# A change to a kernel

A Trainium2 kernel in raw Bass. Each change is traced through the code before it is run; then its result is given, and at the end why.

## The inputs

From the reference program:

~~~python
D_MODEL = 1024
BATCH = 1
SEQ = 1024
DEPTH = 2
DEC_BATCH = 8
DEC_SEQ = 1
PAST_LEN = 2048
PAGE_SIZE = 128
HEAD_DIM = 64
CONV_WIDTH = 256
CONV_K = 3
MLA_HEADS = 8
Q_RANK = 256
KV_RANK = 128
QK_NOPE = 64
QK_ROPE = 32
V_DIM = 64
ROPE_THETA = 10000.0
Q_BLOCK = 128
MLSTM_HEADS = 4
MLSTM_DH = 64
MLSTM_WIDTH = MLSTM_HEADS * MLSTM_DH
MLSTM_CHUNK = 64
MIX_WIDTH = CONV_WIDTH + MLA_HEADS * V_DIM + MLSTM_WIDTH
N_MIX_HEADS = MIX_WIDTH // HEAD_DIM
N_IN = 3 * CONV_WIDTH + Q_RANK + KV_RANK + QK_ROPE + 4 * MLSTM_WIDTH + 2 * MLSTM_HEADS
N_GROUPS = 4
EXPERTS_PER_GROUP = 8
N_EXPERTS = N_GROUPS * EXPERTS_PER_GROUP
TOP_K = 2
D_EXPERT = 256
MOE_BLOCK = 128
D_PLE = 256
DN_ALPHA = (2 * DEPTH) ** 0.25
DN_BETA = (8 * DEPTH) ** -0.25
LN_EPS = 1e-5
RMS_EPS = 1e-6
kernel_name = "hymba_conv_mla_mlstm_hmoe_step"
~~~

The reference program's inputs, by name, type and shape:

~~~text
x_prompt: float32 [1, 1024, 1024]
x_sample: float32 [8, 1, 1024]
cache_ckv: float32 [2, 160, 128, 128]
cache_krope: float32 [2, 160, 128, 32]
state_conv: float32 [2, 8, 2, 256]
state_mlstm_C: float32 [2, 8, 4, 64, 64]
state_mlstm_n: float32 [2, 8, 4, 64]
state_mlstm_m: float32 [2, 8, 4]
page_table: int32 [8, 16]
p_prompt: float32 [2, 1, 1024, 256]
p_sample: float32 [2, 8, 1, 256]
ln0_g: float32 [1024]
ln0_b: float32 [1024]
w_in: float32 [2, 1024, 2216]
conv_w: float32 [2, 3, 256]
q_norm_g: float32 [2, 256]
w_uq: float32 [2, 256, 768]
kv_norm_g: float32 [2, 128]
w_ukv: float32 [2, 128, 1024]
mlstm_gate_b: float32 [2, 8]
mix_norm_g: float32 [2, 1024]
w_out: float32 [2, 1024, 1024]
ln1_g: float32 [2, 1024]
ln1_b: float32 [2, 1024]
w_group: float32 [2, 1024, 4]
b_group: float32 [2, 4]
w_expert: float32 [2, 1024, 32]
b_expert: float32 [2, 32]
e_gate: float32 [2, 32, 1024, 256]
e_up: float32 [2, 32, 1024, 256]
e_down: float32 [2, 32, 256, 1024]
w_pe: float32 [2, 256, 1024]
w_pg: float32 [2, 1024, 1024]
ln2_g: float32 [2, 1024]
ln2_b: float32 [2, 1024]
~~~

## The kernel

This version passes the check below. Parts that the changes do not touch are left out, as marked.

~~~python
from contextlib import ExitStack, nullcontext
import concourse.bass as bass
from concourse import mybir
F32 = mybir.dt.float32
I32 = mybir.dt.int32
ALU = mybir.AluOpType
ACT = mybir.ActivationFunctionType
AX = mybir.AxisListType
ds = bass.ds
P = 128
D = 1024
KC = D // P
SEQ, DECB, PAST = 1024, 8, 2048
DEPTH = 2
TP = SEQ // P
# ... lines 16 to 19 left out
CONVW, QR, KVR, ROPE, NOPE, VD = 256, 256, 128, 32, 64, 64
H, QK = 8, 96
# ... lines 22 to 28 left out
NE, NG, EPG, DE = 32, 4, 8, 256
# ... lines 30 to 37 left out
QUADS = NE * CAP // P
REST = NE * CAP
BLOCKS = 2 * (SEQ + DECB) // (CAP + 1) + 1
XROWS = REST + 2 * (SEQ + DECB) + P
# ... lines 42 to 49 left out
        self.eng, self.sem, self.base, self.steps, self.n = eng, sem, turn * steps, steps, 0
# ... lines 51 to 72 left out
    def sem(self, name):
        s = self.ctx.enter_context(self.nc.semaphore(self.fresh(name)))
        self.sems.append(s.num)
        return s
# ... lines 77 to 104 left out
class PagedCache:
# ... lines 106 to 108 left out
        self.nc, self.ph = ph.nc, ph
# ... lines 110 to 125 left out
    def load(self, eng, d, layer, first, count, phase, sem=None):
        n_phys = d["cache_ckv"].shape[1]
        for p0 in range(first, first + count, 4):
            _, pages = self.nc.values_load_multi_w_load_instructions(self.table[0:1, p0:p0 + 4], engines=[eng.engine], min_val=0, max_val=n_phys - 1)
            for p, page in enumerate(pages, p0):
# ... lines 131 to 140 left out
class FirstPair:
    def __init__(self, ph, place):
# ... lines 143 to 148 left out
        assert D == SEQ == TP * 2 * VD
    def load_qk(self, eng, d, s):
        eng.dma_start(self.qk[0:QK, 2 * s, :], d["QT"][s, :, 0:SEQ]).then_inc(self.qk_loaded[s], 16)
        eng.dma_start(self.qk[0:QK, 2 * s + 1, :], d["KT"][s, :, 0:SEQ]).then_inc(self.qk_loaded[s], 16)
# ... lines 153 to 156 left out
    def load_v(self, eng, d):
        eng.dma_start(self.v[:, :].rearrange("p (b n) -> p b n", b=TP), d["V"][0:SEQ, 0:2 * VD].rearrange("(b p) n -> p b n", p=P)).then_inc(self.v_loaded, 16)
def stream_project_prepare(nc, d, layer, ident, cache, first):
# ... lines 160 to 162 left out
    with Phase(nc) as ph:
# ... lines 164 to 175 left out
        if entry:
            zero = ph.sb("pj_zero", [P, D])
            zero_stored = d["sw"]["zero_stored"]
# ... lines 179 to 181 left out
        wuq = ph.sb("mp_wuq", [P, 2, H * QK])
        wukv = ph.sb("mp_wukv", [P, H, NOPE + VD])
        wuk = ph.sb("mp_wuk", [P, H, NOPE])
# ... lines 185 to 197 left out
        q = ph.sb("mp_q", [P, H, QK])
        qT = ph.sb("mp_qT", [QK, H, P])
        kT = ph.sb("mp_kT", [QK, H, P])
        v = ph.sb("mp_v", [P, H * VD])
# ... lines 202 to 228 left out
        t4 = sm[:, :, :].rearrange("p k (h n) -> p k h n", h=H)
# ... lines 230 to 238 left out
        rows_in = d["sw"]["rows_in"]
# ... lines 240 to 248 left out
        c_stored, k_stored, v_stored, q_stored, y_stored = (ph.sem(n) for n in ("c_stored", "k_stored", "v_stored", "q_stored", "y_stored"))
# ... lines 250 to 264 left out
        with nc.Block() as block:
            @block.sync
            def _(sp):
# ... lines 268 to 283 left out
                else:
                    sp.wait_ge(rows_in, 32 * NT * (layer - 1) + 32)
# ... lines 286 to 303 left out
                for t in range(NT + 1):
# ... lines 305 to 350 left out
                    if is_chunk(u):
                        sp.wait_ge(y_ready, u + 1)
                        sp.dma_start(d["Y"][rows(u), CONVW + H * VD:], y[:, :]).then_inc(y_stored, 16)
                    if t == LAST:
                        sp.wait_ge(z_ready, NZ * LAST + SBANKS)
                        sp.dma_start(d["Z"][PAD + SEQ:PAD + SEQ + DECB], z[0:DECB, LAST % 2, :]).then_inc(z_stored[LAST % 2], 16)
# ... lines 357 to 360 left out
                sp.wait_ge(y_stored, 16 * TP)
# ... lines 362 to 365 left out
            def _(pool):
                if entry:
# ... lines 368 to 370 left out
                    pool.dma_start(d["Z"][0:PAD, 0:C_Q], zero[0:PAD, 0:C_Q]).then_inc(zero_stored, 16)
                    pool.dma_start(d["Y"][SEQ:ROWS], zero[:, :]).then_inc(zero_stored, 16)
                    for r in range(0, XROWS, P):
# ... lines 374 to 376 left out
                        pool.dma_start(d["XR"][r:r + n], zero[0:n, :]).then_inc(zero_stored, 16)
                        if r >= REST:
                            pool.dma_start(d["YR"][r:r + n], zero[0:n, :]).then_inc(zero_stored, 16)
                    pool.wait_ge(zero_stored, 16 * (2 + -(-XROWS // P) + -(-(XROWS - REST) // P)))
                    return
                pool.wait_ge(d["sw"]["last_rows"], 16 * layer)
                for t in range(NT):
# ... lines 384 to 390 left out
                    for k, r in ((0, r1), (1, r2)):
                        pool.indirect_dma_start(r[0:n, :], None, d["YR"], bass.IndirectOffsetOnAxis(ap=row[0:n, k, t:t + 1], axis=0),
                                                bounds_check=XROWS - P - 1, oob_is_err=True).then_inc(rows_in, 16)
            @block.tensor
            def _(pe):
# ... lines 396 to 464 left out
                def keys(u):
                    if u:
                        pe.wait_ge(inter_out, u)
                    for i in range(H // 2):
# ... lines 469 to 575 left out
            def _(dve):
# ... lines 577 to 579 left out
                def sum_and_variance(t):
# ... lines 581 to 583 left out
                    if not entry:
                        dve.wait_ge(rows_in, 32 * NT * (layer - 1) + 32 * (t + 1))
# ... lines 586 to 656 left out
                def latents_out(u):
                    dve.wait_ge(lat_done, u + 1)
                    dve.tensor_copy(cT[:, :, :], f[1][:, 0:3 * P].rearrange("p (c n) -> p c n", c=3)).then_inc(cT_out, 1)
                    if u < LAST:
                        if u:
                            dve.wait_ge(k_stored, 16 * u)
                        dve.tensor_copy(kT[NOPE:QK, :, :], f[1][NOPE:QK, 3 * P:4 * P].unsqueeze(1).broadcast_to([ROPE, H, P])).then_inc(kr_out, 1)
# ... lines 664 to 693 left out
                def rotated(u):
                    dve.wait_ge(q_out, 2 * u + 2)
                    q1, q2 = q[:, :, NOPE:NOPE + HALF], q[:, :, NOPE + HALF:]
                    cosb = trig[:, u:u + 1, 0:HALF].broadcast_to([P, H, HALF])
                    sinb = trig[:, u:u + 1, HALF:].broadcast_to([P, H, HALF])
# ... lines 699 to 719 left out
                def combined(u):
# ... lines 721 to 733 left out
                    if u:
                        dve.wait_ge(y_stored, 16 * u)
# ... lines 736 to 916 left out
PAIRS = H // 2
AT_ORDER = [(7, 0), (6, 1), (5, 2), (4, 3)]
AT_AHEAD = 3
AT_ORDERS = [AT_ORDER[::-1] if j % 2 == 0 else AT_ORDER for j in range(PAIRS)]
AT_UNITS = [(j, s, qb) for j in range(PAIRS) for turn in AT_ORDERS[j] for s in range(2) for qb in turn]
class TurnedGroups:
    def __init__(self):
        self.of_unit = {}
        count = [0, 0]
        for n, (_, s, qb) in enumerate(AT_UNITS):
# ... lines 927 to 930 left out
def attention(nc, d, layer, ident, cache, sample, first):
    units, turned = AT_UNITS, TurnedGroups()
    finished = lambda n: 0 <= n < len(units) and units[n][1] == 1
    order = {n: i for i, n in enumerate(n for n in range(len(units)) if finished(n))}
    with Phase(nc) as ph:
        qk = [first.qk, ph.sb("at_qk", [P, 4, SEQ])]
        v = [first.v, ph.sb("at_v", [P, TP * 2 * VD])]
# ... lines 938 to 945 left out
        y = ph.sb("at_y", [P, 2, TP, 2 * VD])
        sc = [ph.ps(f"at_s{i}", [P, SEQ]) for i in range(2)] + [ph.ps("at_s2", [P, 512])]
        tp = [ph.ps(f"at_tp{i}", [P, 4, P]) for i in range(2)]
        op = ph.ps("at_o", [P, 4, P])
        mask_loaded, loaded, y_stored = ph.sem("mask_loaded"), ph.sem2("loaded"), ph.sem2("y_stored")
# ... lines 951 to 958 left out
        cwr = ph.sb("cv_wr", [P, 3, CONVW])
        cch2 = ph.sb("cv_cch", [P, 2, 3, 2 * CONVW])
        cb2 = ph.sb("cv_b", [P, 2, CONVW])
        u = ph.sb("cv_u", [P, 3, CONVW])
        yc2 = ph.sb("cv_y", [P, 2, CONVW])
        cv_w, cv_state = d["sw"]["cv_w"], d["sw"]["cv_state"]
        cv_in, cv_out = ([d["sw"][f"{n}{s}"] for s in range(2)] for n in ("cv_in", "cv_out"))
        cv = ph.sem("cv")
        with nc.Block() as block:
            @block.sync
            def _(sp):
                def load_pair(j):
                    for s in range(2):
                        sp.dma_start(queries(j, s), d["QT"][2 * j + s, :, 0:SEQ]).then_inc(loaded[j % 2], 16)
                        sp.dma_start(keys(j, s), d["KT"][2 * j + s, :, 0:SEQ]).then_inc(loaded[j % 2], 16)
                    sp.dma_start(values(j), d["V"][0:SEQ, 2 * j * VD:(2 * j + 2) * VD].rearrange("(b p) n -> p b n", p=P)).then_inc(loaded[j % 2], 16)
# ... lines 975 to 1043 left out
            def _(dve):
# ... lines 1045 to 1062 left out
                def normalised(n):
                    j, _, qb = units[n]
                    if qb == AT_ORDERS[j][0][0] and j >= 2:
                        dve.wait_ge(y_stored[j % 2], 16 * (j // 2))
                    dve.wait_ge(y_turned, order[n] // 2 * 2 + 2)
                    dve.tensor_tensor(y[:, j % 2, qb, :].rearrange("p (s n) -> p s n", s=2), op[:, 2 + order[n] % 2, :].rearrange("p (s n) -> p s n", s=2),
                                      inv[:, n // 4 % 2, small(n), :].unsqueeze(2).broadcast_to([P, 2, VD]), ALU.mult).then_inc(y_ready, 1)
# ... lines 1070 to 1072 left out
                    if n < len(units):
                        copies(n)
                        dve.wait_ge(p_ready, n + 1)
                        st.did(dve.reciprocal(inv[:, n // 4 % 2, small(n), units[n][1]:units[n][1] + 1], total[:, n % 4:n % 4 + 1]))
                        st.wait()
                    if n + AT_AHEAD < len(units):
                        maximum(n + AT_AHEAD)
                    if n % 4 == 1 and n > 4:
                        normalised(n - 3)
                        normalised(n - 2)
            @block.scalar
            def _(act):
                def exponentials(n):
                    _, s, qb = units[n]
                    k = n % 4
                    act.wait_ge(mx_ready, n + 1)
                    act.activation(probs[small(n)][s][:, 0:qb + 1, :].rearrange("p b n -> p (b n)"), scores_of(n)[:, 0:(qb + 1) * P], ACT.Exp,
                                   bias=nmx[:, k:k + 1], scale=SCALE, accum_out=total[:, k:k + 1]).then_inc(p_ready, 1)
                def copies(n):
                    for e, k, blocks in turned.of_unit[n]:
                        if e == 1:
                            act.wait_ge(tp_done[1], k + 1)
                            act.activation(pT[small(n)][units[n][1]][:, blocks[0]:blocks[-1] + 1, :],
                                           tp[1][:, blocks[0] % 4:blocks[-1] % 4 + 1, :], ACT.Copy).then_inc(copied[1], 1)
                def output_out(n):
                    act.wait_ge(o_done, order[n] + 1)
                    act.activation(oT[:, order[n] % 2, :], op[:, order[n] % 2, :], ACT.Copy).then_inc(oT_ready, 1)
# ... lines 1100 to 1106 stand in the diff
                    if n < len(units):
                        copies(n)
                    if n + AT_AHEAD < len(units):
                        exponentials(n + AT_AHEAD)
                    if finished(n - 1):
                        output_out(n - 1)
                    if n % 16 == 2 and n > 2:
# ... lines 1114 to 1120 stand in the diff
                OUT_ALL = (8 * TP + 16, 8 * TP)
                st = Steps(pool, cv, 0, 0)
                s0 = PAD + SEQ
                def load(t):
                    s = t % 2
                    for k in range(3):
                        pool.dma_start(cch2[:, s, k, :], d["Z"][ds(t * P + k, P), C_CC:C_CC + 2 * CONVW]).then_inc(cv_in[s], 16)
                    pool.dma_start(cb2[:, s, :], d["Z"][ds(PAD + t * P, P), C_CB:C_CB + CONVW]).then_inc(cv_in[s], 16)
                def load_samples():
                    pool.dma_start(cch2[0:DECB, 0, 2, :], d["Z"][s0:s0 + DECB, C_CC:C_CC + 2 * CONVW]).then_inc(cv_in[0], 16)
                    pool.dma_start(cb2[0:DECB, 0, :], d["Z"][s0:s0 + DECB, C_CB:C_CB + CONVW]).then_inc(cv_in[0], 16)
                def gated(s, n):
                    cch, cb, yc = cch2[:, s], cb2[:, s, :], yc2[:, s, :]
                    for k in range(3):
                        st.did(pool.tensor_tensor(yc[0:n, :] if k == 0 else cch[0:n, k, 0:CONVW], u[0:n, k, :], cwr[0:n, k, :], ALU.mult))
                    for k in range(1, 3):
                        st.wait()
                        st.did(pool.tensor_tensor(yc[0:n, :], yc[0:n, :], cch[0:n, k, 0:CONVW], ALU.add))
                    st.wait()
                    st.did(pool.tensor_tensor(yc[0:n, :], yc[0:n, :], cb[0:n, :], ALU.mult))
                    st.wait()
                pool.dma_start(cwr[:, :, :].rearrange("p k n -> p (k n)"),
                               d["conv_w"].rearrange("l k n -> l (k n)")[ds(layer, 1), :].broadcast_to([P, 3 * CONVW])).then_inc(cv_w, 16)
                load(0)
                sample.clear(pool)
                pool.wait_ge(cv_w, 16 * (layer + 1))
                for t in range(TP):
# ... lines 1148 to 1153 left out
                    for k in range(3):
                        st.did(pool.tensor_tensor(u[:, k, :], cch2[:, s, k, 0:CONVW], cch2[:, s, k, CONVW:], ALU.mult))
# ... lines 1156 to 1159 left out
                    pool.dma_start(d["Y"][rows(t), 0:CONVW], yc2[:, s, :]).then_inc(cv_out[s], 16)
                pool.dma_start(of_layer(d["conv_p"], layer), u[P - 2:P, 2, :]).then_inc(cv_state, 16)
                pool.dma_start(u[0:DECB, 0:2, :], of_layer(d["state_conv"], layer)).then_inc(cv_in[0], 16)
                pool.wait_ge(cv_in[0], IN_ALL[0] * (layer + 1))
                st.did(pool.tensor_tensor(u[0:DECB, 2, :], cch2[0:DECB, 0, 2, 0:CONVW], cch2[0:DECB, 0, 2, CONVW:], ALU.mult))
# ... lines 1165 to 1167 left out
                pool.dma_start(d["Y"][SEQ:SEQ + DECB, 0:CONVW], yc2[0:DECB, 0, :]).then_inc(cv_out[0], 16)
                pool.dma_start(of_layer(d["conv_s"], layer), u[0:DECB, 1:3, :]).then_inc(cv_state, 16)
                cache.load(pool, d, layer, DECB * PAGES - cache.LATE, cache.LATE, 1, d["sw"]["late_pages"])
                for s in range(2):
                    pool.wait_ge(cv_out[s], OUT_ALL[s] * (layer + 1))
                pool.wait_ge(cv_state, 32 * (layer + 1))
BHN, VG, VR = DECB * NH, 4, DH // 4
G_Q, G_K, G_N, G_I, G_F, G_M, G_BI, G_BF, G_ALL = 0, 64, 128, 192, 193, 194, 195, 196, 197
class StepInputs:
# ... lines 1177 to 1183 left out
    def load(self, eng, d, layer):
        z = d["Z"][PAD + SEQ:PAD + SEQ + DECB]
# ... lines 1186 to 1223 left out
class OutputInputs:
# ... lines 1225 to 1235 left out
    def load_y(self, eng, d, t):
        eng.dma_start(self.y[:, t % 2, :], d["Y"][rows(t)]).then_inc(self.y_loaded[t % 2], 16)
# ... lines 1238 to 1243 left out
class SampleInputs:
    def __init__(self, ph):
        self.wukv = ph.sb("sa_wukv", [P, H, NOPE + VD])
        self.qTs = ph.sb("sa_qT", [QK, H, DECB])
# ... lines 1248 to 1261 left out
    def load(self, eng, d, layer):
        eng.dma_start(self.wukv[:, :, :].rearrange("p h n -> p (h n)"), of_layer(d["w_ukv"], layer)).then_inc(self.loaded, 16)
        eng.dma_start(self.qTs[:, :, :], d["QT"][:, :, SEQ:SEQ + DECB].rearrange("h p n -> p h n")).then_inc(self.loaded, 16)
        eng.dma_start(self.krn[:, :], of_layer(d["krope_all"], layer)[SEQ:SEQ + DECB]).then_inc(self.loaded, 16)
        eng.wait_ge(self.cleared, 5)
        eng.dma_start(self.cn[0:DECB, :], of_layer(d["ckv_all"], layer)[SEQ:SEQ + DECB]).then_inc(self.loaded, 16)
        for j in range(4):
            for g in range(2):
                b = 4 * g + j
                eng.dma_start(self.own[32 * j:32 * j + H, g, :], d["c_own"][:, b * H:(b + 1) * H].rearrange("k h -> h k"), allow_slow_non_contiguous=True).then_inc(self.loaded, 16)
# ... lines 1272 to 1274 left out
def sample_attention(nc, d, layer, ident, cache, step, sample, out, first):
    BH = DECB * H
    wukv, qTs, cn, krn, own = sample.wukv, sample.qTs, sample.cn, sample.krn, sample.own
    qlat, qrd, krnT = sample.qlat, sample.qrd, sample.krnT
    NCH = PAGES + 1
    place = {r: n for n, r in enumerate(SA_ROUNDS)}
    with Phase(nc) as ph:
        S = ph.sb("sa_S", [P, 2, SK])
        wukT = ph.sb("sa_wukT", [NOPE, H, P])
        wuv = ph.sb("sa_wuv", [P, H, VD])
        cnT = ph.sb("sa_cnT", [P, DECB])
        cT = first.qk[:, :, :].rearrange("p a n -> p (a n)").rearrange("p (s j c n) -> p s j c n", s=2, j=4, c=4)
        krT = ph.sb("sa_krT", [P, 2, 4, P])
        pT = ph.sb("sa_pT", [P, NCH, P])
        mxp = ph.sb("sa_mxp", [P, 2, 5])
        mx = ph.sb("sa_mx", [P, 2])
        nmx = ph.sb("sa_nmx", [P, 2])
        total = ph.sb("sa_total", [P, 2])
        inv = ph.sb("sa_inv", [P, 2])
        on = ph.sb("sa_on", [P, 2, KVR])
        ol = ph.sb("sa_ol", [P, H, DECB])
        att = ph.sb("sa_att", [DECB, H * VD])
        hsq = ph.sb("sa_hsq", [P, D])
        hss = ph.sb("sa_hss", [P, 16])
        hsd = ph.sb("sa_hsd", [P, 16])
        y0 = out.y[:, 0, :].rearrange("p (h n) -> p h n", h=16)
        tpb = [ph.ps(f"sa_tp{i}", [P, 4, P]) for i in range(4)]
        ktp = ph.ps("sa_ktp", [P, 4, P])
        scp = [ph.ps(f"sa_sc{i}", [P, 512]) for i in range(2)]
        misc = ph.ps("sa_misc", [P, 512])
        prep, q_ready, tp_done, out_dve, out_act = (ph.sem(n) for n in ("prep", "q_ready", "tp_done", "out_dve", "out_act"))
        sc_done, S_ready, steps, mx_ready, p_ready = (ph.sem(n) for n in ("sc_done", "S_ready", "steps", "mx_ready", "p_ready"))
# ... lines 1307 to 1322 stand in the diff
            @block.tensor
            def _(pe):
                def turned(r):
                    kind, i = SA_ROUNDS[r]
                    g, n = divmod(i, 4)
                    for j in range(4):
                        if r:
                            pe.wait_ge((out_dve, out_act)[j % 2], (3 if j % 2 == 0 else 2) * (r - 1) + j // 2 + 1)
                        for c in range(4):
                            if kind == "T":
                                src = cache.ckv((4 * g + j) * PAGES + 4 * n + c)
                            else:
                                src = S[:, i, (4 * j + c) * P:(4 * j + c + 1) * P]
                            last = pe.transpose(tpb[j][:, c, :], src, ident[:, :])
                        last.then_inc(tp_done, 1)
                    if r:
                        pe.wait_ge(out_dve, 3 * r)
                    if kind == "T":
                        for j in range(4):
                            first = (4 * g + j) * PAGES + 4 * n
                            last = pe.transpose(ktp[:, j, :], cache.kr(first, 4), ident[:, :])
                    else:
                        pe.wait_ge(S_padded, 1)
                        last = pe.transpose(ktp[:, 0, :], S[:, i, PAST:PAST + P], ident[:, :])
                    last.then_inc(tp_done, 1)
                def scores(i):
                    g, n = divmod(i, 4)
# ... lines 1350 to 1377 left out
                for h in range(H):
# ... lines 1379 to 1382 left out
                for h in range(H):
# ... lines 1384 to 1387 left out
                pe.wait_ge(d["sw"]["late_pages"], 32 * cache.LATE * (layer + 1))
# ... lines 1389 to 1414 left out
                for h in range(H):
                    last = pe.matmul(misc[0:DECB, h * VD:(h + 1) * VD], ol[:, h, :], wuv[:, h, :], start=True, stop=True)
                last.then_inc(att_done, 1)
            @block.vector
            def _(dve):
# ... lines 1420 to 1454 left out
                for g in range(4):
                    st.did(dve.tensor_copy(qrd[32 * g:32 * g + 32, :, g, 0:H], qTs[NOPE:QK, :, :].rearrange("p h b -> p b h")))
# ... lines 1457 to 1465 left out
                st.did(dve.tensor_copy(qlat[:, :, 0:H], misc[:, 64:64 + BH].rearrange("p (h b) -> p b h", h=H)))
# ... lines 1467 to 1497 left out
                dve.tensor_copy(ol[:, :, :].rearrange("p h (g j) -> p h g j", g=2),
                                tpb[0][:, 0:2, :].rearrange("p g (j h) -> p h g j", h=32)[:, 0:H]).then_inc(ol_ready, 1)
                dve.wait_ge(att_done, 1)
                dve.tensor_copy(att[:, :], misc[0:DECB, 0:H * VD]).then_inc(att_ready, 1)
# ... lines 1502 to 1542 left out
NR = NG + NE
# ... lines 1544 to 1548 left out
SLOTS = 5
XSLOTS = 4
def first_quad(e):
    return UNITS * e * UNIT // P
# ... lines 1553 to 1556 left out
def rest_turns(eng, used):
    with eng.Fori(0, -(-BLOCKS // SLOTS)) as r:
        with eng.If(SLOTS * r < used):
            for i in range(SLOTS):
                with eng.If(SLOTS * r + i < used):
                    yield SLOTS * r + i
def mix_route_experts(nc, d, layer, ident, step, out):
# ... lines 1564 to 1566 left out
    with Phase(nc) as ph:
# ... lines 1568 to 1580 left out
        idx = ph.sb("ro_idx", [P, NE])
        idxm = ph.sb("ro_idxm", [P, EPG])
        valid = ph.sb("ro_valid", [P, NT])
        before = ph.sb("ro_before", [P, P])
# ... lines 1585 to 1595 left out
        big = ph.sb("ro_big", [P, NT, NE])
        OH = ph.sb("ro_OH", [P, 2, NT, NE])
        OS = ph.sb("ro_OS", [P, NT, NE])
        pre = ph.sb("ro_pre", [P, NT, NE])
        rank = ph.sb("ro_rank", [P, NT, NE])
        cnt = ph.sb("ro_cnt", [P, NE])
        cnti = ph.sb("ro_cnti", [P, NE], I32)
        nb = ph.sb("ro_nb", [P, NE])
        one = ph.sb("ro_one", [P, NE])
        incl = ph.sb("ro_incl", [P, NE])
        start = ph.sb("ro_start", [P, NE])
        bincl = ph.sb("ro_bincl", [P, NE])
        bstart = ph.sb("ro_bstart", [P, NE])
        tx = ph.sb("ro_tx", [P, NE])
        ty = ph.sb("ro_ty", [P, NE])
# ... lines 1611 to 1634 left out
        wgu = [place.at(f"ex_wgu{s}", o, [P, 2, KC, DE]) for s, o in enumerate(slot_at)]
        wd = [place.at(f"ex_wd{s}", o + WGU_B, [P, 2, D]) for s, o in enumerate(slot_at)]
        xe = h1[:, 0:XSLOTS, :]
        xT = place.at("ex_xT", R_HT + SLOT_B, [P, 2, KC, P])
        sil = place.at("ex_sil", R_HT + SLOT_B + 2 * ROW_B, [P, 2, DE])
        he = place.at("ex_h", R_HT + SLOT_B + 2 * ROW_B + 2048, [P, 2, DE])
        heT = place.at("ex_hT", R_WPG, [P, 2, 2, P])
        ye = place.at("ex_y", R_WPG + 2048 + SLOT_B, [P, 2, D])
        assert slot_at[1] + SLOT_B <= R_END
        assert R_HT + SLOT_B + 2 * ROW_B + 4096 <= R_WPG and R_WPG + 2048 + SLOT_B + 2 * ROW_B <= slot_at[4]
        bank = [ph.ps(f"op_bank{i}", [P, 512]) for i in range(8)]
        four = lambda i: bank[i][:, :].rearrange("p (c n) -> p c n", c=4)
        pair = lambda i: bank[i][:, :].rearrange("p (c n) -> p c n", c=2)
        typ, tph = (four(0), four(1)), (four(4), four(5))
        op, lp, lb = (bank[2], bank[3]), bank[6], bank[7]
        gpair = ((bank[4], bank[5]), (bank[0], bank[1]))
        ptp = bank[7][:, 0:2 * P].rearrange("p (c n) -> p c n", c=2)
        msp = bank[7]
        tpe, gu, htp, yp = (four(0), four(1)), (pair(2), pair(3)), (bank[4], bank[5]), (bank[6], bank[7])
        htp = [b[:, 0:2 * P].rearrange("p (c n) -> p c n", c=2) for b in htp]
        c_loaded, r_loaded, wpg_loaded, p_loaded = ph.sem("c_loaded"), ph.sem("r_loaded"), ph.sem("wpg_loaded"), ph.sem2("p_loaded")
        x_loaded, base_stored = ph.sem2("x_loaded"), ph.sem2("base_stored")
        steps, sq_done, ms_ready, sd_done = (ph.sem(n) for n in ("steps", "sq_done", "ms_ready", "sd_done"))
        y_ready, ty_done, ty_dve, ty_act, o_done = (ph.sem(n) for n in ("y_ready", "ty_done", "ty_dve", "ty_act", "o_done"))
        x_ready, var_ready, xd_done, h1_ready = (ph.sem(n) for n in ("x_ready", "var_ready", "xd_done", "h1_ready"))
        th_done, th_dve, th_act, l_done, fold_steps, lT_ready, lb_done, l_ready = (
            ph.sem(n) for n in ("th_done", "th_dve", "th_act", "l_done", "fold_steps", "lT_ready", "lb_done", "l_ready"))
        pt_done, pT_ready, g_done, e_done = (ph.sem(n) for n in ("pt_done", "pT_ready", "g_done", "e_done"))
        sig_done, mul_done, base_ready = (ph.sem(n) for n in ("sig_done", "mul_done", "base_ready"))
        r_steps, r_act, r_pe, r_ready = (ph.sem(n) for n in ("r_steps", "r_act", "r_pe", "r_ready"))
# ... lines 1665 to 1671 stand in the diff
        y_dve, rest_ended, last_rows = ph.sem("y_dve"), ph.sem("rest_ended"), d["sw"]["last_rows"]
        rest_free, rest_in, rest_tp, rest_xT, rest_gu, rest_sil, rest_h = (
            ph.sem(n) for n in ("rest_free", "rest_in", "rest_tp", "rest_xT", "rest_gu", "rest_sil", "rest_h"))
        rest_ht, rest_hT, rest_y, rest_out, rest_stored = (ph.sem(n) for n in ("rest_ht", "rest_hT", "rest_y", "rest_out", "rest_stored"))
        scattered = d["sw"]["scattered"]
        SCATTERS = 16 * 2 * NT
        TOTAL = 2
        CONSTS = 16 * 7
        assert QUADS * P == REST and QUADS >= XSLOTS and QUADS % 2 == 0
        with nc.Block() as block:
            @block.sync
            def _(sp):
# ... lines 1684 to 1689 stand in the diff
                    sp.dma_start(buf, src).then_inc(r_loaded, 16)
                load_x(1)
                for t in range(NT - 2):
                    sp.wait_ge(ty_done, 2 * (t + 1))
                    if t + 2 == NT - 1:
                        sp.wait_ge(s_out, 64)
                    out.load_y(sp, d, t + 2)
                    if t:
                        sp.wait_ge(x_ready, 2 * t)
                    load_x(t + 2)
                    if t == SAMPLE_PARTS:
                        sp.wait_ge(s_ready, 1)
                        sp.dma_start(d["Y"][SEQ:SEQ + DECB, CONVW + H * VD:].rearrange("b (q n) -> b q n", n=VR), ysm[:, :]).then_inc(s_out, 16)
                        sp.dma_start(of_layer(d["C_s"], layer).rearrange("r (g m) -> (r g) m", g=VG), step.C[:, :, :].rearrange("p v n -> p (v n)")).then_inc(s_out, 16)
                        sp.dma_start(of_layer(d["n_s"], layer), n1[0:P:VG, :]).then_inc(s_out, 16)
                        sp.dma_start(of_layer(d["m_s"], layer).rearrange("(r o) -> r o", o=1), msc[0:P:VG, 10:11]).then_inc(s_out, 16)
                    if t == 2:
                        for buf, src in ((wpe[:, :, :].rearrange("p k n -> p (k n)"), of_layer(d["w_pe"], layer).rearrange("(p k) n -> p (k n)", k=2)),
                                         (idx[:, :], d["c_idx"]), (valid[:, :], d["c_valid"]), (before[:, :], d["c_before"]), (part[:, :], d["c_part"])):
                            sp.dma_start(buf, src).then_inc(r_loaded, 16)
                        out.load_weights(sp, d, layer, wpg, "w_pg", wpg_loaded)
                def load_rows(q):
# ... lines 1712 to 1720 stand in the diff
                sp.wait_ge(h1_ready, NT)
                for e in range(2):
                    load_gate_up(e)
                    load_down(e)
                sp.wait_ge(r_ready, 2)
                sp.dma_start(tab[:, :].rearrange("o (b n) -> o b n", n=4), tabp[:, :]).then_inc(tab_loaded, 16)
                sp.wait_ge(scattered, SCATTERS * (layer + 1))
                for q in range(XSLOTS):
                    sp.wait_ge(base_ready, q + 1)
                    load_rows(q)
                sp.wait_ge(g_done, 2 * 6)
                load_gate_up(2)
                load_down(2)
                sp.wait_ge(e_done, NT)
                load_gate_up(3)
                load_down(3)
                for s in range(2):
                    sp.wait_ge(base_stored[s], 16 * (NT // 2 + 1 - s))
                load_gate_up(4)
                load_down(4)
                todo = [(last_quad(e - SLOTS) + 0.5, 0, load_gate_up, e) for e in range(SLOTS, NE)]
                todo += [(last_quad(e - SLOTS) + 1.5, 1, load_down, e) for e in range(SLOTS, NE)]
                todo += [(q - XSLOTS - 0.5, 2, load_rows, q) for q in range(XSLOTS, QUADS)]
                for _, kind, load, n in sorted(todo, key=lambda a: a[0:2]):
                    if kind == 0:
                        sp.wait_ge(gu_done, last_quad(n - SLOTS) + 1)
                    elif kind == 1:
                        sp.wait_ge(y_all_done, last_quad(n - SLOTS) + 1)
# ... lines 1749 to 1753 left out
                for b in rest_turns(sp, used):
                    e = sp.value_load(tab[0:1, ds(4 * b, 1)], min_val=0, max_val=NE - 1)
# ... lines 1756 to 1758 left out
                    for n, w in enumerate(("e_gate", "e_up")):
                        sp.dma_start(wgu[0][:, n].rearrange("p k n -> p (k n)"),
# ... lines 1761 to 1764 left out
            def _(pool):
                pool.wait_ge(dx_ready, 1)
                for t in range(NT):
                    m = P if t < TP else DECB
                    for k in range(2):
                        pool.indirect_dma_start(d["XR"], bass.IndirectOffsetOnAxis(ap=dx[0:m, k, t:t + 1], axis=0),
                                                h1[0:m, t, :], None, bounds_check=XROWS - P - 1, oob_is_err=True).then_inc(scattered, 16)
            @block.tensor
            def _(pe):
# ... lines 1774 to 1907 left out
                first_gate(1, range(0, KC // 2))
                logits_turned(NT - 2)
                logits(NT - 1)
                first_gate(1, range(KC // 2, KC))
                logits_turned(NT - 1)
                for t in range(NT):
                    if t == TP:
                        rows_turned(0)
                    if t:
                        gates(t)
                    else:
                        pe.wait_ge(l_ready, NT)
                        p_turned(0)
                    if t == 1:
                        pe.wait_ge(r_ready, 2)
                    if t + 1 < NT:
                        p_turned(t + 1)
                    embeddings(t)
                    if t == 0:
                        pe.wait_ge(r_ready, 1)
                        pe.wait_ge(pT_ready, 2)
                        pe.matmul(bank[6][:, 0:NT * NE], ones[:, :], OS[:, :, :].rearrange("p t e -> p (t e)"), start=True, stop=True)
                        pe.matmul(bank[7][:, 0:NT * NE], before[:, :], OS[:, :, :].rearrange("p t e -> p (t e)"), start=True, stop=True).then_inc(r_pe, 1)
                def units(q):
                    for j, e in enumerate(experts_of(q)):
                        yield slice(j * UNIT, (j + 1) * UNIT), e % SLOTS
                def gate_up(q):
# ... lines 1935 to 1944 stand in the diff
                    last.then_inc(gu_done, 1)
                def hidden_turned(q):
                    pe.wait_ge(h_ready, q + 1)
                    if q == 0:
                        pe.wait_ge(sig_done, 2 * NT)
                    for c in range(2):
                        last = pe.transpose(htp[q % 2][:, c, :], he[:, q % 2, c::2], ident[:, :])
                    last.then_inc(ht_done, 1)
                def down(q):
                    if q:
                        pe.wait_ge(y_dve, 2 * q)
                    pe.wait_ge(hT_ready, q + 1)
                    for e in range(NE):
                        if first_quad(e) == q:
                            pe.wait_ge(wd_in[e % SLOTS], 16 * (e // SLOTS + 1))
                    for n in range(2):
                        for c in range(2):
                            for part, s in units(q):
                                last = pe.matmul(yp[n][part, :], heT[:, q % 2, c, part], wd[s][:, c, n * 512:(n + 1) * 512], start=(c == 0), stop=(c == 1),
                                                 skip_group_check=True)
                        if n == 0:
                            last.then_inc(y_done, 1)
                    last.then_inc(y_all_done, 1)
                for q in range(QUADS):
                    gate_up(q)
                    if q + 1 < QUADS:
                        rows_turned(q + 1)
# ... lines 1972 to 1978 left out
                for b in rest_turns(pe, used):
# ... lines 1980 to 1984 left out
                    for c in range(KC):
                        last = pe.matmul(gu[0], xT[:, 0, c, :], wgu[0][:, :, c, :], start=(c == 0), stop=(c == KC - 1))
# ... lines 1987 to 1999 left out
            def _(act):
# ... lines 2001 to 2081 left out
                def stored_rows(q):
                    act.wait_ge(y_dve, 2 * q + 2)
                    act.dma_start(d["YR"][rows(q)], ye[:, q % 2, :]).then_inc(stored[q % 2] if q < QUADS - 1 else last_rows, 16)
# ... lines 2085 to 2105 left out
            def _(dve):
# ... lines 2107 to 2289 left out
                for k in range(2):
                    q.did(TT(OH[:, k], OH[:, k], bt(valid[:, :], NE), ALU.mult))
# ... lines 2292 to 2328 left out
                for t in range(1, NT):
                    q.wait()
                    q.did(TT(pre[:, t, :], tot[:, (t - 1) * NE:t * NE], pre[:, t - 1, :], ALU.add))
                q.wait()
                do(TT(cnt[:, :], tot[:, (NT - 1) * NE:NT * NE], pre[:, NT - 1, :], ALU.add))
                do(TT(rank[:, :, :].rearrange("p t e -> p (t e)"), bef[:, 0:NT * NE], pre[:, :, :].rearrange("p t e -> p (t e)"), ALU.add))
# ... lines 2335 to 2346 left out
                do(TT(big[:, :, :], big[:, :, :], ty[:, :].unsqueeze(1).broadcast_to([P, NT, NE]), ALU.mult))
                do(TT(rank[:, :, :], rank[:, :, :], tx[:, :].unsqueeze(1).broadcast_to([P, NT, NE]), ALU.add))
# ... lines 2349 to 2362 left out
                do(dve.tensor_copy(tabf[:, 2:3], bincl[:, NE - 1:NE]))
# ... lines 2364 to 2405 left out
def combine_last(nc, d, layer, ident):
    w_tok, row = d["sb_weight"], d["sb_row"]
    with Phase(nc) as ph:
# ... lines 2409 to 2423 left out
        loaded, gathered = ([ph.sem(f"{n}{t}") for t in range(NT)] for n in ("loaded", "rows_in"))
# ... lines 2425 to 2428 left out
        with nc.Block() as block:
# ... lines 2430 to 2442 left out
            def _(pool):
                pool.wait_ge(d["sw"]["last_rows"], 16 * LAYERS)
# ... lines 2445 to 2493 left out
                for t in range(NT):
                    sum_and_variance(t)
                    if t:
                        gain(t - 1)
                    scale(t)
                gain(NT - 1)
            @block.scalar
            def _(act):
                for t in range(NT):
                    for k in range(2):
                        act.activation(diag[:, k, t, :], ident[:, :], ACT.Copy, scale=w_tok[:, k, t:t + 1]).then_inc(diag_ready, 1)
                for t in range(NT):
                    k = t % 2
                    act.wait_ge(var_ready, t + 1)
                    act.activation(sd[:, k:k + 1], ve[:, k:k + 1], ACT.Sqrt).then_inc(sqrt_done, 1)
                    act.wait_ge(scale_ready, t + 1)
                    if t >= 4:
                        act.wait_ge(stored[t % 4], 16 * (t // 4))
                    act.activation(o[:, t % 4, :], acc[t % 4][:, :], ACT.Identity, bias=shift[:, k:k + 1], scale=rs[:, k:k + 1]).then_inc(scaled, 1)
def decoder_trunk(nc, d):
    Phase.made.clear()
    for name, shape in (("Z", (PAD + ROWS, N_IN)), ("XR", (XROWS, D)), ("YR", (XROWS, D)),
                        ("Y", (ROWS, D)), ("QT", (H, QK, ROWS)), ("KT", (H, QK, ROWS)), ("V", (ROWS, H * VD)),
                        ("BASE", (ROWS, D)), ("DECAY", (NH, P))):
        d[name] = nc.dram_tensor(f"scratch_{name}", shape, F32, kind="Internal").ap()
    with ExitStack() as ctx:
        ident = ctx.enter_context(nc.sbuf_tensor("ident", [P, P], F32))
# ... lines 2521 to 2527 stand in the diff
                @block.sync
                def _(sp):
                    sp.dma_start(ident[:, :], d["c_ident"]).then_inc(got, 16)
                    sp.wait_ge(got, 16)
        for layer in range(LAYERS):
            with Phase(nc) as samples:
                step = StepInputs(samples)
                out = OutputInputs(nc, samples)
                with Phase(nc) as prompt:
                    cache = PagedCache(prompt)
                    first = FirstPair(prompt, out.place)
                    stream_project_prepare(nc, d, layer, ident, cache, first)
                    cache.grow()
                    sample = SampleInputs(prompt)
                    attention(nc, d, layer, ident, cache, sample, first)
                    sample_attention(nc, d, layer, ident, cache, step, sample, out, first)
                mix_route_experts(nc, d, layer, ident, step, out)
        combine_last(nc, d, LAYERS - 1, ident)
LAYERS = DEPTH
def constants():
    import numpy as np
    inv = (np.float32(10000.0) ** (-np.arange(HALF, dtype=np.float32) / np.float32(HALF))).astype(np.float32)
    pos = np.concatenate([np.arange(SEQ), np.full(P, PAST)]).astype(np.float32)
    ang = (pos[:, None] * inv).astype(np.float32)
    q, k = np.arange(P)[:, None], np.arange(P)[None, :]
    return {
        "c_ident": np.eye(P, dtype=np.float32),
# ... lines 2555 to 2557 left out
        "c_own": np.repeat(np.where(np.eye(DECB) > 0, 0.0, NEG).astype(np.float32), H, 1),
        "c_rep": np.repeat(np.eye(DECB * NH, dtype=np.float32), 4, 1),
        "c_idx": np.tile(np.arange(NE, dtype=np.float32), (P, 1)),
        "c_valid": (np.arange(NT)[None, :] * P + q < SEQ + DECB).astype(np.float32),
# ... lines 2562 to 2565 left out
OUTS = [("y_all", (ROWS, D)), ("ckv_all", (DEPTH, ROWS, KVR)), ("krope_all", (DEPTH, ROWS, ROPE)),
        ("conv_p", (DEPTH, 2, CONVW)), ("C_p", (DEPTH, NH, DH, DH)), ("n_p", (DEPTH, NH, DH)), ("m_p", (DEPTH, NH)),
        ("conv_s", (DEPTH, DECB, 2, CONVW)), ("C_s", (DEPTH, DECB * NH, DH * DH)), ("n_s", (DEPTH, DECB * NH, DH)),
        ("m_s", (DEPTH, DECB * NH))]
PLAIN = ["cache_ckv", "cache_krope", "state_conv", "state_mlstm_C", "state_mlstm_n", "state_mlstm_m", "page_table",
         "ln0_g", "ln0_b", "w_in", "conv_w", "q_norm_g", "w_uq", "kv_norm_g", "w_ukv", "mlstm_gate_b", "mix_norm_g",
         "w_out", "ln1_g", "ln1_b", "e_gate", "e_up", "e_down", "w_pe", "w_pg", "ln2_g", "ln2_b"]
def laid_out(inputs):
    import numpy as np
    a = {n: np.ascontiguousarray(inputs[n]) for n in PLAIN}
    rest = ROWS - SEQ - DECB
# ... lines 2577 to 2585 left out
def kernel(**inputs):
# ... lines 2587 to 2597 left out
    y, ckv, kr, dec = o["y_all"], o["ckv_all"], o["krope_all"], SEQ + DECB
    return (y[None, :SEQ], y[SEQ:dec, None], ckv[:, None, :SEQ], kr[:, None, :SEQ], o["conv_p"][:, None],
            o["C_p"][:, None], o["n_p"][:, None], o["m_p"][:, None],
            ckv[:, SEQ:dec, None], kr[:, SEQ:dec, None], o["conv_s"],
            o["C_s"].reshape(DEPTH, DECB, NH, DH, DH), o["n_s"].reshape(DEPTH, DECB, NH, DH),
            o["m_s"].reshape(DEPTH, DECB, NH))
~~~

## The check

Each version is built for the chip and then run in the instruction-level simulator with its race detector on. The run must end, and the outputs must be finite and agree with the reference within bounds. A version can fail by a data race, a semaphore race, a deadlock, NaN or inf, wrong values, a read of memory that it has not written, or a refusal by the build. The simulator fills memory that was never written with NaN and refuses most reads of bytes that still belong to an earlier tile. The race detector takes semaphore waits and drains, with what follows from them, as order. Queue order serves between TensorE's matmuls and transposes, except in the row-tile case below; on another engine it does not order a compute instruction's write after an earlier compute instruction's read, whatever the distance. It also counts as data races, when nothing orders them, two engines on one PSUM bank and 32-partition quadrant, reads included; two matmuls from different row tiles of one tiling mode into one bank and quadrant; and two Pool instructions in which different Q7 cores both read or both write the same 16 partitions, the cores being counted from each operand's start partition. A wait on an engine's compute instruction covers its earlier compute instructions. Most reads of SBUF or PSUM bytes last written under another tensor's name are refused, padding included.

## Change 1, to the kernel above

~~~diff
--- before.py
+++ after.py
@@ -1100,7 +1100,7 @@
                 def pair_stored(j):
                     act.wait_ge(y_ready, 8 * (j + 1))
                     act.dma_start(d["Y"][0:SEQ, CONVW + 2 * j * VD:CONVW + (2 * j + 2) * VD].rearrange("(b p) n -> p b n", p=P),
-                                  y[:, j % 2]).then_inc(y_stored[j % 2], 16)
+                                  y[:, j % 2]).then_inc(y_stored[j % 2] if j < PAIRS - 1 else d["sw"]["last_pair"], 16)
                 for n in range(AT_AHEAD):
                     exponentials(n)
                 for n in range(len(units) + 2):
@@ -1114,7 +1114,7 @@
                         pair_stored(n // 16 - 1)
                 pair_stored(PAIRS - 1)
                 for s in range(2):
-                    act.wait_ge(y_stored[s], 16 * PAIRS // 2)
+                    act.wait_ge(y_stored[s], 16 * (PAIRS // 2 - s))
             @block.gpsimd
             def _(pool):
                 IN_ALL = (32 * TP + 48, 32 * TP)
@@ -1307,16 +1307,16 @@
         o_done, on_ready, oT_done, ol_ready = (ph.sem(n) for n in ("o_done", "on_ready", "oT_done", "ol_ready"))
         S_padded = ph.sem("S_padded")
         hsq_done, hms_ready, hsd_done, hy_ready = (ph.sem(n) for n in ("hsq_done", "hms_ready", "hsd_done", "hy_ready"))
-        att_done, att_ready, out_done = (ph.sem(n) for n in ("att_done", "att_ready", "out_done"))
+        att_done, att_ready = ph.sem("att_done"), ph.sem("att_ready")
         assert nc.sbuf_base <= out.free_below, (nc.sbuf_base, out.free_below)
         with nc.Block() as block:
             @block.sync
             def _(sp):
                 step.load(sp, d, layer)
+                sp.wait_ge(d["sw"]["last_pair"], 16 * (layer + 1))
                 out.load_first(sp, d, layer)
                 sp.wait_ge(att_ready, 1)
-                sp.dma_start(d["Y"][SEQ:SEQ + DECB, CONVW:CONVW + H * VD], att[:, :]).then_inc(out_done, 16)
-                sp.wait_ge(out_done, 16)
+                sp.dma_start(d["Y"][SEQ:SEQ + DECB, CONVW:CONVW + H * VD], att[:, :]).then_inc(d["sw"]["sample_heads"], 16)
             @block.gpsimd
             def _(pool):
                 pool.memset(S[:, :, PAST + DECB:], 0.0).then_inc(S_padded, 1)
@@ -1665,7 +1665,7 @@
         s_steps, s_acts, s_rep, s_ready, s_out = (ph.sem(n) for n in ("s_steps", "s_acts", "s_rep", "s_ready", "s_out"))
         tab_loaded, dx_ready = ph.sem("tab_loaded"), ph.sem("dx_ready")
         x_in = [ph.sem(f"x_in{i}") for i in range(XSLOTS)]
-        gu_in, wd_in = ([ph.sem(f"{n}{i}") for i in range(SLOTS)] for n in ("gu_in", "wd_in"))
+        gu_in, gu_rest_in, wd_in = ([ph.sem(f"{n}{i}") for i in range(SLOTS)] for n in ("gu_in", "gu_rest_in", "wd_in"))
         stored = ph.sem2("stored")
         y_all_done, tp_done, xT_dve, gu_done = (ph.sem(n) for n in ("y_all_done", "tp_done", "xT_dve", "gu_done"))
         sil_done, h_ready, ht_done, hT_ready, y_done = (ph.sem(n) for n in ("sil_done", "h_ready", "ht_done", "hT_ready", "y_done"))
@@ -1684,6 +1684,7 @@
                 def load_x(t):
                     sp.dma_start(h1[:, t, :], d["y_all"][rows(t)]).then_inc(x_loaded[t % 2], 16)
                 load_x(0)
+                sp.wait_ge(d["sw"]["sample_heads"], 16 * (layer + 1))
                 sp.dma_start(b1[:, :], row_of_layer(d["ln1_b"], layer)).then_inc(c_loaded, 16)
                 for buf, src in ((rb[:, :], row_of_layer(d["b_route"], layer)),
                                  (wr[:, :, :].rearrange("p k n -> p (k n)"), of_layer(d["w_route"], layer).rearrange("(p k) n -> p (k n)", k=KC))):
@@ -1712,9 +1713,10 @@
                     sp.dma_start(xe[:, q % XSLOTS, :], d["XR"][rows(q)]).then_inc(x_in[q % XSLOTS], 16)
                 def load_gate_up(e, src=None, done=None):
                     s = e % SLOTS
-                    for n, w in enumerate(("e_gate", "e_up")):
-                        sp.dma_start(wgu[s][:, n].rearrange("p k n -> p (k n)"),
-                                     d[w][layer, e].rearrange("(p k) n -> p (k n)", k=KC)).then_inc(gu_in[s], 16)
+                    for c in range(0, KC, KC // 2):
+                        for n, w in enumerate(("e_gate", "e_up")):
+                            sp.dma_start(wgu[s][:, n, c:c + KC // 2], d[w][layer, e].rearrange("(p k) n -> p k n", k=KC)[:, c:c + KC // 2]).then_inc(
+                                (gu_in if c == 0 else gu_rest_in)[s], 16)
                 def load_down(e):
                     s = e % SLOTS
                     sp.dma_start(wd[s][:, :].rearrange("p k n -> p (k n)"), d["e_down"][layer, e].rearrange("(p k) n -> p (k n)", k=2)).then_inc(wd_in[s], 16)
@@ -1935,10 +1937,11 @@
                     pe.wait_ge(xT_dve, 2 * q + 2)
                     if q < 2:
                         pe.wait_ge(mul_done, TP + q)
-                    for e in range(NE):
-                        if first_quad(e) == q:
-                            pe.wait_ge(gu_in[e % SLOTS], 32 * (e // SLOTS + 1))
                     for c in range(KC):
+                        if c % (KC // 2) == 0:
+                            for e in range(NE):
+                                if first_quad(e) == q:
+                                    pe.wait_ge((gu_in if c == 0 else gu_rest_in)[e % SLOTS], 32 * (e // SLOTS + 1))
                         for part, s in units(q):
                             last = pe.matmul(gu[q % 2][part], xT[:, q % 2, c, part], wgu[s][:, :, c, :], start=(c == 0), stop=(c == KC - 1),
                                              skip_group_check=True)
@@ -2521,7 +2524,7 @@
         d["sb_weight"] = ctx.enter_context(nc.sbuf_tensor("route_weight", [P, 2, NT], F32))
         d["sb_row"] = ctx.enter_context(nc.sbuf_tensor("route_row", [P, 2, NT], mybir.dt.uint32))
         d["sw"] = {n: ctx.enter_context(nc.semaphore(f"sw_{n}")) for n in
-                   ("zero_stored", "cv_w", "cv_in0", "cv_in1", "cv_out0", "cv_out1", "cv_state", "late_pages", "scattered", "rows_in", "last_rows")}
+                   ("zero_stored", "cv_w", "cv_in0", "cv_in1", "cv_out0", "cv_out1", "cv_state", "late_pages", "scattered", "rows_in", "last_rows", "last_pair", "sample_heads")}
         with Phase(nc) as ph:
             got = ph.sem("ident_loaded")
             with nc.Block() as block:
~~~

### Trace

1. The hunks in order.
- Attention, `pair_stored`: the increment of the store of `y[:, j % 2]` (`at_y`) moves to `d["sw"]["last_pair"]` for j = 3.
- Attention, end of ScalarE stream: the final waits become `16 * (PAIRS // 2 - s)`.
- `sample_attention`: `out_done` goes. SP waits on `last_pair` before `out.load_first`, and the store of `att` increments `sample_heads` with no wait after it.
- `mix_route_experts`: five new semaphores `gu_rest_in`. SP waits on `sample_heads` after `load_x(0)`.
- `load_gate_up`: two DMAs of [P, 8·256] become four of [P, 4, 256], on `gu_in` (c = 0) and `gu_rest_in` (c = 4).
- `gate_up` on TensorE: the waits move into the `c` loop at c = 0 and c = 4.
- `decoder_trunk`: two more names in `d["sw"]`.

2. Counts on `y_stored`. PAIRS = 4. Stores j = 0 and j = 2 give `y_stored[0]` 32; j = 1 gives `y_stored[1]` 16; j = 3 gives `last_pair` 16. The final waits are 16·(2−0) = 32 and 16·(2−1) = 16, both reachable. `dve.wait_ge(y_stored[j % 2], 16 * (j // 2))` asks 16 at j = 2 and 16 at j = 3, met by j = 0 and j = 1. No wait in the printed code needs the old second increment of `y_stored[1]`. This closes on the arithmetic.

3. The `last_pair` semaphore. Layer 0 brings 16, layer 1 brings 32, and `sp.wait_ge(d["sw"]["last_pair"], 16 * (layer + 1))` asks 16 and 32. It is entered in the outer `ExitStack`, not in a Phase, so the `sems` list of the attention Phase does not hold it. Could two increments satisfy one wait? Layer 1's store comes long after SP passed layer 0's wait, with whole phases between. Can the wait block for ever? The store waits only on `y_ready >= 32`; 64 units hold 32 finished ones, each normalised once. It closes.

4. Does the store in flight read bytes that `sample_attention` overwrites? The source is `at_y[:, 1]`, 8·128·4 = 4096 bytes. Both Phases open at the same base, inside `prompt` after `SampleInputs`. Before `at_y` come `at_qk` 4·1024·4 = 16384 and `at_v` 4096, in all 20480, then tensors in lines 938 to 945, which are left out. The second half of `at_y` therefore starts at 20480 + L + 4096 = 24576 + L.
The other side: `sa_S` is at least 2·2176·4 = 17408, since it is read to PAST+P; `sa_wukT` 4096 (21504); `sa_wuv` 2048 (23552); `sa_cnT` 32 (23584); `sa_krT` 4096 (27680); `sa_pT` 17·512 = 8704 (36384); the small five 72 (36456); `sa_on` 1024 (37480); `sa_ol` 256 (37736); `sa_att` 2048 (39784); `sa_hsq` 4096 (43880); two of 64 (44008).
Overlap needs L below 19432. The names used but not printed include `probs` and `pT`, two sizes by two streams each; with 8 and 4 blocks of 512 bytes they make 12288 each, 24576 together. Their shapes are not shown, but the use `[:, 0:qb + 1, :]` with qb up to 7 for each of two streams demands 8 blocks in the larger ones and 4 in the smaller. That puts L at 24576 or more and `at_y[:, 1]` at 49152 or more, above 44008, provided those buffers are in lines 938 to 945. The sample Phase's own tensors then miss it.

5. What else is written there in that Phase? `out` sits at a fixed place, and `assert nc.sbuf_base <= out.free_below` lets its buffers lie above the sample tensors, where `at_y` may be. The `out.load_first` loads come after the wait on `last_pair`, so they are ordered behind the full count of 16, which the Trainium skill's DMA page names as the point where all data has landed. `step.load` goes ahead of the wait, but `step` is allocated in `samples`, outside `prompt`. The DRAM side also closes: `out.load_first` and later `load_y` read `Y` on SP, after that same wait.

6. The store of `att`. Without the wait the DMA may still read `sa_att` while `mix_route_experts` begins. `sample_heads` gets 16 per layer, and SP waits 16·(layer+1) in the next Phase; only SP issues and waits, so no count can be mixed up. For DRAM, rows SEQ to SEQ+7 of `Y` are loaded by `load_y` for t = 8, on SP, after the wait. That closes for `Y`.

7. Who in the mix Phase may write the bytes of `sa_att` before the store has read them? `load_x(0)` goes out first and writes `h1[:, 0, :]`. `sa_att` lies at least 37736 bytes above the sample base, which is itself above the page cache and `SampleInputs`; 8·16 pages of 128 columns would alone be 64 KiB. The mix tensors start lower, at the end of `samples`, and the offsets of `h1` and of the step scratch are in left-out lines. SP's `b1`, `rb`, `wr` and later loads come after the wait. The first writes of VectorE and ScalarE are left out; the printed GpSimd stream begins at `dx_ready`, late. The question stays open on unseen addresses; the printed lines show no overlap.

8. Halved weight loads. `wgu[s][:, n, c:c + KC // 2]` is [P, 4, 256]; the source `(p k) n -> p k n` is [P, 8, 256], cut to [P, 4, 256]. Element k of partition p is row 8p+k as before. Four DMAs fill n = 0, 1 and both halves. Each adds 16: `gu_in[s]` 32 per expert, `gu_rest_in[s]` 32 per expert. Partitions lead on the SBUF side and the last dim is contiguous.

9. TensorE waits. For e = 0 the limits are 32 on both; for e = 5 (slot 0) 64; for e = 31 (slot 1, 31//5 = 6) 224, and slot 1 is loaded for e = 1, 6, …, 31, seven times 32 = 224. At c = 0 the matmuls read `wgu[s][:, :, 0, :]`, covering c 0 to 3 from `gu_in`; at c = 4 the second wait covers 4 to 7. An expert that continues into a later quad was awaited in its first quad, earlier on the same queue.

10. Reuse of slots. Load of e = 5 waits `gu_done` of the last quad of e = 0; that increment sits on the last matmul, after both waits, so neither count can be met by the next load, and the overwrite is behind all reads. Does the mid-group wait deadlock? SP issues all four DMAs in one call with no wait between. The rest blocks load `wgu[0]` with lines 1756 to 1764 partly left out; `gu_in` totals are unchanged, so any unseen wait on it stands.

11. Names. The generator yields three lists for three names. `out_done` has no other printed use. The Phase holds under a hundred semaphores.

12. Weighing. Counts, shapes and slot reuse close. The riskiest new access is the read of `sa_att` still in flight in the mix Phase, closed for SP's loads after `load_x(0)` by `sp.wait_ge(d["sw"]["sample_heads"], 16 * (layer + 1))` and open for early writers on unseen lines; a data race there would be the likeliest failure. The printed lines point to a pass.

Verdict before the run: it passes the check (chance of passing: 70 in 100).

### Result

The version passed the check.

## Why change 1 passed

A near version failed with a data race:

~~~text
RaceCondition: Single-core race (core 0)
WRITE(op_b1_9161) without proper synchronization with prior op READ(sa_att) that updates sw_sample_heads to 16, but this WRITE only waited on sw_sample_heads >= 0. Both are SDMA packets (numbered per (queue, engine) ring, over the whole run, in the order their producers registered them): prior is packets on HWDGE queue of SP (qSPDynamicHW) engines 0,1,2,3,4,5,6,7 (#364 on engine 0); current is packets on HWDGE queue of SP (qSPDynamicHW) engines 0,1,2,3,4,5,6,7,8,9,10,11,12,13,14,15 (#366 on engine 0): the two DMAs spray these bytes over their engines differently (or the simulator does not know [cut]
[cut]
~~~

From that version to this one (the hunks that bear on the fault; 3 others are left out):

~~~diff
--- before.py
+++ after.py
@@ -1685,4 +1685,5 @@
                     sp.dma_start(h1[:, t, :], d["y_all"][rows(t)]).then_inc(x_loaded[t % 2], 16)
                 load_x(0)
+                sp.wait_ge(d["sw"]["sample_heads"], 16 * (layer + 1))
                 sp.dma_start(b1[:, :], row_of_layer(d["ln1_b"], layer)).then_inc(c_loaded, 16)
                 for buf, src in ((rb[:, :], row_of_layer(d["b_route"], layer)),
@@ -1694,5 +1695,4 @@
                     if t + 2 == NT - 1:
                         sp.wait_ge(s_out, 64)
-                        sp.wait_ge(d["sw"]["sample_heads"], 16 * (layer + 1))
                     out.load_y(sp, d, t + 2)
                     if t:
~~~

The riskiest point is the `att` store left in flight when `sample_attention` ends. Its source `sa_att` is freed, and `mix_route_experts` lays new tensors over those bytes.

Removing `sp.wait_ge(out_done, 16)` is sound only if a later wait precedes the first overlapping write that is not already ordered after the store's read, as a later DMA write on the same ring of the same engine would be. Here that is `sp.wait_ge(d["sw"]["sample_heads"], 16 * (layer + 1))`, directly after `load_x(0)` and before the `b1` load.

The near version held that same wait under `if t + 2 == NT - 1:`, just ahead of the last `load_y`. That protected the read of `Y` in DRAM but not the SBUF source. Its message names the pair: WRITE(op_b1_9161) against READ(sa_att), with `sw_sample_heads` waited only to >= 0. The store ran on engines 0 to 7, the `b1` load on 0 to 15.

The rule is from the Trainium skill's DMA page: nothing orders two DMAs across engines, even when they share a queue; the full completion count does.

The split weight loads also hold: each half brings 32 per expert on its own semaphore, awaited at c = 0 and c = 4.

`load_x(0)` still precedes the wait. The address of `h1` is not printed; the pass reports no race there.

On a chip. No chip run of this version is shown, and a pass in the simulator leaves that open.

The trace in hindsight. The forecast was right. Step 7 decided it: SP's "`b1`, `rb`, `wr` and later loads come after the wait". The near version's message shows `b1` to be a real overlap, though the trace could not tell which tensor lies over `sa_att`.

One inference goes too far. Step 10's "`gu_in` totals are unchanged, so any unseen wait on it stands" holds for the count alone: 32 on `gu_in` now covers only chunks 0 to 3 of an expert's gate and up weights, so an unseen wait meant to cover the whole would no longer do so. The sums recount: 44008 bytes for the sample tensors with `SK` at its least, 2176, 19432 as the bound on L that follows from it, 224 for e = 31, 32 and 16 for the final `y_stored` waits.

Step 4 rested on left-out lines for `SK` and for the shapes of `probs` and `pT`, and step 7 on unseen addresses and early writers of other engines. The pass settles, for the simulator, that neither these nor `load_x(0)` raised a reported race.

To carry over. When the drain of a store is moved into a later phase, place the wait before the first write that reuses the store's SBUF source, not merely before the read of its DRAM destination; being on the same DMA queue does not order the two where their packets run on different engines.
